# A change to a kernel

A Trainium2 kernel in Tile. Each change is traced through the code before it is run; then its result is given, and at the end why.

## The inputs

From the reference program:

~~~python
D_MODEL = 1024
BATCH = 1
SEQ = 4096
DEPTH = 1
N_MIXERS = 4
N_MEM = 256
MIX_WIDTH = D_MODEL
XATTN_HEADS = 4
XATTN_HEAD_DIM = 64
XATTN_WIDTH = XATTN_HEADS * XATTN_HEAD_DIM
TOK_WIDTH = MIX_WIDTH - XATTN_WIDTH
GMLP_CHUNK = 128
GMLP_HEAD_DIM = 128
GMLP_HEADS = TOK_WIDTH // GMLP_HEAD_DIM
HGRN_HEAD_DIM = 128
HGRN_HEADS = TOK_WIDTH // HGRN_HEAD_DIM
HGRN_CHUNK = 16
POOL_WINDOWS = (2, 4, 8, 16)
POOL_GROUP = TOK_WIDTH // len(POOL_WINDOWS)
LRU_HEAD_DIM = 128
LRU_HEADS = TOK_WIDTH // LRU_HEAD_DIM
CONV_WIDTH = 4
LRU_C = 8.0
ALPHA = (2 * DEPTH) ** 0.25
BETA = (8 * DEPTH) ** -0.25
LN_EPS = 1e-5
RMS_EPS = 1e-6
IN_WIDTH_A = 2 * TOK_WIDTH + XATTN_WIDTH + MIX_WIDTH
IN_WIDTH_B = 3 * TOK_WIDTH + XATTN_WIDTH + MIX_WIDTH
IN_WIDTH_C = TOK_WIDTH + XATTN_WIDTH + MIX_WIDTH
IN_WIDTH_D = TOK_WIDTH + XATTN_WIDTH + MIX_WIDTH
kernel_name = 'hybrid_gmlp_hgrn2_pool_rglru_trunk'
_drawn_inputs = setup_inputs
def setup_inputs(seed: int = 0) -> dict:
    key = jax.random.key(seed)
    ks = jax.random.split(key, 24)
    f32 = jnp.float32
    def nrm(k, shape, scale):
        return jax.random.normal(k, shape, f32) * scale
    nA, nB, nC, nD = n_of_kind(0), n_of_kind(1), n_of_kind(2), n_of_kind(3)
    u = jax.random.uniform(ks[22], (nD, TOK_WIDTH), f32, minval=0.9, maxval=0.999)
    s = u ** (1.0 / LRU_C)
    return {
        'x': nrm(ks[0], (BATCH, SEQ, D_MODEL), 1.0),
        'mem': nrm(ks[1], (BATCH, N_MEM, D_MODEL), 1.0),
        'mem_kv_w': nrm(ks[2], (D_MODEL, 2 * XATTN_WIDTH), D_MODEL ** -0.5),
        'ln_g': 1.0 + nrm(ks[3], (DEPTH, D_MODEL), 0.02),
        'ln_b': nrm(ks[4], (DEPTH, D_MODEL), 0.02),
        'w_out': nrm(ks[5], (DEPTH, MIX_WIDTH, D_MODEL), BETA * MIX_WIDTH ** -0.5),
        'hgrn_lb_logits': 1.0 + nrm(ks[6], (DEPTH, TOK_WIDTH), 0.1),
        'a_w_in': nrm(ks[7], (nA, D_MODEL, IN_WIDTH_A), D_MODEL ** -0.5),
        'a_w_s': nrm(ks[8], (nA, GMLP_HEADS, GMLP_CHUNK, GMLP_CHUNK), GMLP_CHUNK ** -0.5),
        'a_b_s': 1.0 + nrm(ks[9], (nA, GMLP_HEADS, GMLP_CHUNK), 0.02),
        'b_w_in': nrm(ks[10], (nB, D_MODEL, IN_WIDTH_B), D_MODEL ** -0.5),
        'b_norm_g': 1.0 + nrm(ks[11], (nB, TOK_WIDTH), 0.02),
        'c_w_in': nrm(ks[12], (nC, D_MODEL, IN_WIDTH_C), D_MODEL ** -0.5),
        'c_w_pool': nrm(ks[13], (nC, len(POOL_WINDOWS), POOL_GROUP, POOL_GROUP), POOL_GROUP ** -0.5),
        'c_scale': 1.0 + nrm(ks[14], (nC, TOK_WIDTH), 0.02),
        'd_w_in': nrm(ks[15], (nD, D_MODEL, IN_WIDTH_D), D_MODEL ** -0.5),
        'd_conv_w': nrm(ks[16], (nD, CONV_WIDTH, TOK_WIDTH), CONV_WIDTH ** -0.5),
        'd_conv_b': nrm(ks[17], (nD, TOK_WIDTH), 0.02),
        'd_w_gx': nrm(ks[18], (nD, LRU_HEADS, LRU_HEAD_DIM, LRU_HEAD_DIM), LRU_HEAD_DIM ** -0.5),
        'd_b_gx': nrm(ks[19], (nD, LRU_HEADS, LRU_HEAD_DIM), 0.02),
        'd_w_ga': nrm(ks[20], (nD, LRU_HEADS, LRU_HEAD_DIM, LRU_HEAD_DIM), LRU_HEAD_DIM ** -0.5),
        'd_b_ga': nrm(ks[21], (nD, LRU_HEADS, LRU_HEAD_DIM), 0.02),
        'd_a_param': jnp.log(s) - jnp.log1p(-s),
    }
def setup_inputs(seed=0):
    import zlib
    import numpy as np
    out = dict(_drawn_inputs(seed))
    spreads = {}
    factors = {'mem': 3.781, 'mem_kv_w': 3.664, 'ln_g': 3.0, 'ln_b': 2.876, 'a_b_s': 8.0}
    for name, (base, spread) in spreads.items():
        noise = np.random.default_rng([zlib.crc32(name.encode()), seed]).standard_normal(out[name].shape)
        drawn = base * np.exp(spread * noise) if base else spread * noise
        out[name] = __import__('jax').numpy.asarray(drawn.astype(out[name].dtype))
    for name, factor in factors.items():
        out[name] = (out[name] * factor).astype(out[name].dtype)
    return out
~~~

## The kernel

This version passes the check below.

~~~python
from contextlib import ExitStack
import concourse.bass as bass
import concourse.tile as tile
from concourse import mybir
from concourse._compat import with_exitstack
F32 = mybir.dt.float32
F32R = mybir.dt.float32r
AF = mybir.ActivationFunctionType
ALU = mybir.AluOpType
AX = mybir.AxisListType
P = 128
T = 4096
D = 1024
KD = D // P
KH = KD // 2
TOK = 768
XW = 256
NH = 6
HEADS = 4
HD = 64
M = 256
TB = 256
NB = T // TB
EPS = 1e-5
ALPHA = 2.0 ** 0.25
SCALE = HD ** -0.5
WIDTH = (512, 512, 384, 512)
SLICE0 = (0, 4, 8, 11)
SLOT = 4096
@with_exitstack
def trunk_kernel(ctx, tc, xT, x, memT, w_kv, wl, wsT, bsT, ln_g, ln_b, out):
    nc = tc.nc
    const = ctx.enter_context(tc.tile_pool(name="const", bufs=1))
    ringp = ctx.enter_context(tc.tile_pool(name="ringp", bufs=9))
    stagep = ctx.enter_context(tc.tile_pool(name="stagep", bufs=3))
    dram = ctx.enter_context(tc.tile_pool(name="dram", bufs=1, space=bass.MemoryType.DRAM))
    def f(ap):
        return ap.bitcast(F32)
    arena = const.tile([P, 8 * SLOT], F32R, name="arena")
    mhalf = const.tile([P, NH], F32, name="mhalf")
    nc.vector.memset(mhalf, -0.5)
    def ring():
        return ringp.tile([P, 2, KH, P], F32R, name="xc", tag="xc")
    def raw_tile():
        return stagep.tile([P, KH, 2 * P], F32, name="raw", tag="raw", bufs=3)
    def sum_tile():
        return stagep.tile([P, KH, P], F32, name="sums", tag="sums", bufs=3)
    def cs_tile():
        return stagep.tile([P, 512], F32, name="cs", tag="cs", bufs=6)
    def split(hi, lo, src):
        nc.scalar.copy(hi, src)
        nc.vector.tensor_tensor(lo, src, f(hi), op=ALU.subtract)
    def x_parts(r0, r1):
        a11, a21 = r0[:, :, :P], r0[:, :, P:]
        a12, a22 = r1[:, :, :P], r1[:, :, P:]
        s1, s2, s3, s4 = (sum_tile() for _ in range(4))
        tt = nc.gpsimd.tensor_tensor
        yield a11
        tt(s1, a21, a22, op=ALU.add)
        tt(s2, s1, a11, op=ALU.subtract)
        yield s2
        yield s1
        yield a12
        tt(s3, a11, a21, op=ALU.subtract)
        yield s3
        tt(s4, a12, s2, op=ALU.subtract)
        yield s4
        yield a22
    def w_parts(r0, r1):
        b11, b12 = r0[:, :, :P], r0[:, :, P:]
        b21, b22 = r1[:, :, :P], r1[:, :, P:]
        t1, t2, t3, t4 = (sum_tile() for _ in range(4))
        tt = nc.gpsimd.tensor_tensor
        yield b11
        tt(t1, b12, b11, op=ALU.subtract)
        tt(t2, b22, t1, op=ALU.subtract)
        yield t2
        yield t1
        yield b21
        tt(t3, b22, b12, op=ALU.subtract)
        yield t3
        yield b22
        tt(t4, b21, t2, op=ALU.subtract)
        yield t4
    def load_pair(src0, src1):
        r0, r1 = raw_tile(), raw_tile()
        nc.sync.dma_start(r0, src0)
        nc.sync.dma_start(r1, src1)
        return r0, r1
    def parts_of(src, make):
        tiles = []
        for part in make(*load_pair(src[:, :KH, :], src[:, KH:, :])):
            t = ring()
            split(t[:, 0], t[:, 1], part)
            tiles.append(t)
        return tiles
    def view(off, n):
        return arena[:, off:off + 2 * KH * n].rearrange("p (h k n) -> p h k n", h=2, k=KH)
    w_d = [None] + [[dram.tile([P, 2, KH, WIDTH[g]], F32, name=f"wd{g}_{i}") for i in range(7)]
                    for g in range(1, 4)]
    places = [
        [i * SLOT for i in range(7)],
        [7 * SLOT] + [i * SLOT for i in range(6)],
        [6 * SLOT, 6 * SLOT + 3072] + [i * 3072 for i in range(5)],
        [28672 - 4096, 28672, 0, 4096, 8192, 12288 + 4096, 12288 + 8192],
    ]
    places[3] = [24576 - 1024, 28672 - 1024, 0, 4096, 8192, 12288, 16384]
    def first_weights():
        for j in range(WIDTH[0] // P):
            js = slice(j * P, (j + 1) * P)
            for i, part in enumerate(w_parts(*load_pair(wl[SLICE0[0] + j, 0], wl[SLICE0[0] + j, 1]))):
                w = view(places[0][i], WIDTH[0])
                split(w[:, 0, :, js], w[:, 1, :, js], part)
    def prepare_slice(n):
        g = max(i for i in range(4) if SLICE0[i] <= n)
        j = n - SLICE0[g]
        js = slice(j * P, (j + 1) * P)
        for i, part in enumerate(w_parts(*load_pair(wl[n, 0], wl[n, 1]))):
            t = ring()
            split(t[:, 0], t[:, 1], part)
            nc.sync.dma_start(w_d[g][i][:, :, :, js], f(t))
    def weights(g, load=True):
        ws = [view(o, WIDTH[g]) for o in places[g]]
        if load:
            for w, d in zip(ws, w_d[g]):
                nc.sync.dma_start(f(w), d)
        return ws
    def product(acc, t, w, first):
        for k in range(KH):
            for i, (a, b) in enumerate(((0, 0), (0, 1), (1, 0))):
                nc.tensor.matmul(acc, t[:, a, k, :], w[:, b, k, :], start=first and k == 0 and i == 0,
                                 stop=k == KH - 1 and i == 2, skip_group_check=True)
    def gemm(psum, xs, ws, n, done):
        def acc(name):
            return psum.tile([P, 512], F32, name=name, tag="acc")[:, :n]
        def cs():
            return cs_tile()[:, :n]
        ax = acc("accx")
        product(ax, xs[0], ws[0], True)
        s1 = cs()
        nc.scalar.copy(s1, ax)
        aw = acc("accw")
        product(aw, xs[1], ws[1], True)
        u2 = cs()
        nc.vector.tensor_tensor(u2, aw, s1, op=ALU.add)
        aq = acc("accq")
        product(aq, xs[2], ws[2], True)
        s5 = cs()
        nc.scalar.copy(s5, aq)
        nc.gpsimd.tensor_tensor(s5, s5, s1, op=ALU.add)
        product(ax, xs[3], ws[3], False)
        done(0, 0, ax)
        product(aw, xs[4], ws[4], False)
        nc.vector.tensor_tensor(s5, aw, s5, op=ALU.add)
        done(1, 1, s5)
        product(aq, xs[5], ws[5], False)
        nc.vector.tensor_tensor(u2, aq, u2, op=ALU.add)
        done(0, 1, u2)
        product(aw, xs[6], ws[6], False)
        nc.vector.tensor_tensor(s1, aw, s1, op=ALU.add)
        done(1, 0, s1)
    def transposed(dst, src, c):
        nc.vector.transpose(dst[:, :, c, :], src)
    z1_d = [dram.tile([P, 2, TOK], F32, name=f"z1d{b}") for b in range(NB)]
    q_d = [dram.tile([HEADS, P, TB], F32, name=f"qd{b}") for b in range(NB)]
    gx_d = [dram.tile([2, P, TB], F32, name=f"gxd{b}") for b in range(NB)]
    z_d = [dram.tile([KD, P, TB], F32, name=f"zd{b}") for b in range(NB)]
    x_d = [[dram.tile([P, 2, KH, P], F32, name=f"xd{b}_{i}") for i in range(7)] for b in range(NB)]
    p_d = [dram.tile([2 * HEADS, P, TB], F32, name=f"pd{i}") for i in range(2)]
    def scatter(dst, src):
        dv = dst.rearrange("k (j i) (q s) -> q i (k j) s", j=4, q=4)
        for q in range(4):
            nc.sync.dma_start(dv[q], src[q * 32:(q + 1) * 32].rearrange("i j c t -> i j (c t)"))
    for g in range(2):
        with tc.tile_pool(name=f"mix{g}", bufs=1) as pool, \
                tc.tile_pool(name=f"acc{g}", bufs=6, space=bass.MemoryType.PSUM) as psum, \
                tc.tile_pool(name=f"oth{g}", bufs=2, space=bass.MemoryType.PSUM) as psum2:
            bs = pool.tile([P, NH], F32, name="bs")
            wm = pool.tile([P, 2, 3, P], F32R, name="wm")
            if g == 0:
                first_weights()
            nxt = parts_of(xT[0], x_parts)
            ws = weights(g, load=g > 0)
            nc.sync.dma_start(bs, bsT)
            wraw = pool.tile([P, 3, P], F32, name="wraw", tag="vg")
            nc.sync.dma_start(wraw, wsT[:, 3 * g:3 * g + 3, :])
            nc.gpsimd.affine_select(out=wraw, in_=wraw, pattern=[[0, 3], [1, P]], compare_op=ALU.is_ge,
                                    fill=0.0, base=0, channel_multiplier=-1)
            split(wm[:, 0], wm[:, 1], wraw)
            for b in range(NB):
                xs = nxt
                if g == 1:
                    for i, t in enumerate(xs):
                        nc.sync.dma_start(x_d[b][i], f(t))
                if b + 1 < NB:
                    nxt = parts_of(xT[b + 1], x_parts)
                if g == 0 and b % 2 == 1 and b // 2 < 7:
                    prepare_slice(SLICE0[1] + b // 2)
                elif g == 1 and b % 4 == 1:
                    prepare_slice(SLICE0[3] + b // 4)
                vg = pool.tile([P, 3, 2, P], F32, name="vg", tag="vg")
                u = pool.tile([P, 2, 3 * P], F32, name="u", bufs=2)
                if g == 0:
                    qq = pool.tile([P, 2, HEADS, 2, HD], F32, name="qq")
                    qt = pool.tile([P, 16, 2, 32], F32, name="qt")
                else:
                    gt = pool.tile([P, 8, 2, 32], F32, name="gt")
                def done(i, j, ap):
                    if j == 0:
                        nc.scalar.activation(vg[:, :, i, :], ap[:, :3 * P].rearrange("p (g c) -> p g c", g=3),
                                             AF.Gelu_apprx_tanh)
                    else:
                        nc.scalar.activation(u[:, i, :], ap[:, :3 * P], AF.Gelu_apprx_tanh)
                    rest = ap[:, 3 * P:]
                    if g == 0:
                        rest = rest.rearrange("p (h d) -> p h d", h=2)
                        hi, lo = (qq[:, i, 2 * j:2 * j + 2, a, :] for a in range(2))
                        nc.scalar.copy(hi.bitcast(F32R), rest)
                        nc.vector.tensor_tensor(lo.bitcast(F32R), rest, hi, op=ALU.subtract)
                    else:
                        transposed(gt[:, 4 * j:4 * j + 4], rest, i)
                gemm(psum, xs, ws, 512, done)
                if g == 0:
                    for c in range(2):
                        transposed(qt, qq[:, c].rearrange("p h a d -> p (h a d)"), c)
                    dv = q_d[b].rearrange("h (j i) (c q t) -> c q i (h j) t", j=4, c=2, q=4)
                    for c in range(2):
                        for q in range(4):
                            nc.sync.dma_start(dv[c, q], qt[q * 32:(q + 1) * 32, :, c, :])
                else:
                    scatter(gx_d[b], gt)
                st = pool.tile([P, 3, 2, 6], F32, name="st", bufs=2)
                mv = pool.tile([P, 3, 2, 2], F32, name="mv", bufs=2)
                rs = pool.tile([P, 3, 2], F32, name="rs", bufs=2)
                nm = pool.tile([P, 3, 2], F32, name="nm", bufs=2)
                for c in range(2):
                    for h in range(3):
                        nc.vector.bn_stats(st[:, h, c, :], vg[:, h, c, :])
                for c in range(2):
                    for h in range(3):
                        nc.vector.bn_aggr(mv[:, h, c, :], st[:, h, c, :])
                nc.vector.tensor_scalar(rs, mv[:, :, :, 1], EPS, None, op0=ALU.add)
                nc.gpsimd.tensor_tensor(rs, rs, mhalf.rearrange("p (h c) -> p h c", c=2), op=ALU.pow)
                nc.vector.scalar_tensor_tensor(nm, mv[:, :, :, 0], -1.0, rs, op0=ALU.mult, op1=ALU.mult)
                for c in range(2):
                    for h in range(3):
                        nc.scalar.activation(vg[:, h, c, :], vg[:, h, c, :], AF.Identity,
                                             bias=nm[:, h, c:c + 1], scale=rs[:, h, c:c + 1])
                vn = pool.tile([P, 2, 3, 2, P], F32R, name="vn")
                split(vn[:, 0], vn[:, 1], vg)
                for h in range(3):
                    ps = psum2.tile([P, 2, P], F32, name="mixed", tag="oth")
                    for i, (a, v) in enumerate(((0, 0), (0, 1), (1, 0))):
                        nc.tensor.matmul(ps, wm[:, a, h, :], vn[:, v, h, :, :], start=i == 0, stop=i == 2)
                    hs = slice(h * P, (h + 1) * P)
                    nc.vector.scalar_tensor_tensor(u[:, :, hs], ps, bs[:, 3 * g + h:3 * g + h + 1], u[:, :, hs],
                                                   op0=ALU.add, op1=ALU.mult)
                nc.sync.dma_start(z1_d[b][:, :, 3 * g * P:3 * (g + 1) * P], u)
    with tc.tile_pool(name="att", bufs=1) as pool, \
            tc.tile_pool(name="acc2", bufs=5, space=bass.MemoryType.PSUM) as psum, \
            tc.tile_pool(name="oth2", bufs=3, space=bass.MemoryType.PSUM) as psum2:
        base = 5 * 3072
        def region(n):
            nonlocal base
            base += n
            return arena[:, base - n:base]
        kst = region(2048).rearrange("p (a h m) -> p a h m", a=2, h=HEADS)
        vst = region(1024).rearrange("p (a h d) -> p a h d", a=2, h=HEADS)
        pT = region(4096).rearrange("p (a j t) -> p a j t", a=2, j=2 * HEADS)
        qss = [region(1024).rearrange("p (h t) -> p h t", h=HEADS) for _ in range(2)]
        def oth(name):
            return psum2.tile([P, 2, TB], F32, name=name, tag="oth")
        def load_x(b):
            tiles = []
            for d in x_d[b]:
                t = ring()
                nc.sync.dma_start(f(t), d)
                tiles.append(t)
            return tiles
        def memory():
            pk, pv = oth("pk"), oth("pv")
            for h in range(4):
                mr, w0 = raw_tile(), raw_tile()
                mrv = mr[:, :2, :]
                nc.sync.dma_start(mrv, memT[:, 2 * h:2 * h + 2, :])
                wv = w0.rearrange("p (k a) c -> p k (a c)", k=2)
                nc.sync.dma_start(wv, w_kv.rearrange("(k p) c -> p k c", p=P)[:, 2 * h:2 * h + 2, :])
                mt = ring().rearrange("p h k c -> p h (k c)").rearrange("p h (k m) -> p h k m", k=2)
                split(mt[:, 0], mt[:, 1], mrv)
                for kk in range(2):
                    k = 2 * h + kk
                    wt = ring().rearrange("p h k c -> p h (k c)")
                    split(wt[:, 0], wt[:, 1], wv[:, kk, :])
                    for j in range(2):
                        for i, (a, b) in enumerate(((0, 0), (0, 1), (1, 0))):
                            nc.tensor.matmul(pk[:, j, :], wt[:, a, j * P:(j + 1) * P], mt[:, b, kk, :],
                                             start=k == 0 and i == 0 and j == 0, stop=k == KD - 1 and i == 2,
                                             skip_group_check=True)
                    for j in range(2):
                        for i, (a, b) in enumerate(((0, 0), (0, 1), (1, 0))):
                            nc.tensor.matmul(pv[:, j, :], mt[:, a, kk, j * P:(j + 1) * P], wt[:, b, 2 * P:],
                                             start=k == 0 and i == 0 and j == 0, stop=k == KD - 1 and i == 2,
                                             skip_group_check=True)
            for h in range(HEADS):
                hp, j = divmod(h, 2)
                s = slice(j * HD, (j + 1) * HD)
                o = slice((1 - j) * HD, (2 - j) * HD)
                split(kst[s, 0, h], kst[s, 1, h], pk[s, hp, :])
                nc.vector.tensor_copy(kst[o, 0, h], f(kst[s, 0, h]))
                nc.vector.tensor_copy(kst[o, 1, h], f(kst[s, 1, h]))
            for mh in range(2):
                for h in range(HEADS):
                    e = h % 2
                    split(vst[:, mh, h, e * HD:(e + 1) * HD], vst[:, mh, h, (1 - e) * HD:(2 - e) * HD],
                          pv[:, mh, h * HD:(h + 1) * HD])
        def scores(b):
            qs = qss[b % 2]
            nc.sync.dma_start(f(qs), q_d[b].rearrange("h p t -> p h t"))
            pts = [raw_tile().rearrange("p k c -> p (k c)").rearrange("p (j c t) -> p j c t", j=16, c=2)
                   for _ in range(2)]
            for c in range(2):
                for hp in range(2):
                    ps = oth("sc")
                    for e in range(2):
                        for i in range(2):
                            nc.tensor.matmul(ps[:, e, :], qs[:, 2 * hp + e, c * P:(c + 1) * P], kst[:, i, 2 * hp + e, :],
                                             start=i == 0, stop=i == 1)
                    nm = pool.tile([P, 2], F32, name="nm", bufs=2)
                    sm = pool.tile([P, 2], F32, name="sm", bufs=2)
                    nc.vector.tensor_reduce(nm, ps, axis=AX.X, op=ALU.max)
                    nc.vector.tensor_scalar(nm, nm, -SCALE, None, op0=ALU.mult)
                    p = sum_tile().rearrange("p k c -> p (k c)").rearrange("p (h m) -> p h m", h=2)
                    for e in range(2):
                        nc.scalar.activation(p[:, e, :], ps[:, e, :], AF.Exp, bias=nm[:, e:e + 1], scale=SCALE,
                                             accum_out=sm[:, e:e + 1])
                    nc.vector.reciprocal(sm, sm)
                    nc.gpsimd.tensor_tensor(p, p, sm.unsqueeze(2).broadcast_to([P, 2, M]), op=ALU.mult)
                    transposed(pts[hp], p.rearrange("p h m -> p (h m)"), c)
            for hp in range(2):
                scatter(p_d[b % 2][4 * hp:4 * hp + 4], pts[hp])
        def weights_of(b):
            nc.sync.dma_start(f(pT[:, 1]), p_d[b % 2].rearrange("k p t -> p k t"))
            split(pT[:, 0], pT[:, 1], f(pT[:, 1]))
        def attend(b, gx):
            zx = pool.tile([P, 2, TB], F32, name="zx")
            for hp in range(2):
                ps = oth("at")
                for e in range(2):
                    h = 2 * hp + e
                    for i, (mh, a) in enumerate(((0, 0), (0, 1), (1, 0), (1, 1))):
                        nc.tensor.matmul(ps[:, e, :], vst[:, mh, h, :], pT[:, a, 2 * h + mh, :],
                                         start=i == 0, stop=i == 3)
                for e in range(2):
                    s = slice(e * HD, (e + 1) * HD)
                    o = slice((1 - e) * HD, (2 - e) * HD)
                    nc.scalar.copy(zx[s, hp, :], ps[o, e, :])
                    nc.vector.tensor_tensor(zx[s, hp, :], ps[s, e, :], zx[s, hp, :], op=ALU.add)
            nc.vector.tensor_tensor(zx, zx, gx, op=ALU.mult)
            nc.sync.dma_start(z_d[b][NH:].rearrange("k p t -> p k t"), zx)
        memory()
        ws = weights(2)
        nxt = load_x(0)
        scores(0)
        weights_of(0)
        for b in range(NB):
            xs = nxt
            if b + 1 < NB:
                nxt = load_x(b + 1)
            z1 = pool.tile([P, 2, TOK], F32, name="z1", bufs=2)
            nc.sync.dma_start(z1, z1_d[b])
            gx = pool.tile([P, 2, TB], F32, name="gx", bufs=2)
            nc.sync.dma_start(gx, gx_d[b].rearrange("k p t -> p k t"))
            nc.scalar.activation(gx, gx, AF.Silu)
            zt = pool.tile([P, 24, 2, 32], F32, name="zt")
            def done(i, j, ap):
                gate = ap
                if (i, j) == (0, 0):
                    gate = cs_tile()[:, :384]
                nc.scalar.activation(gate, ap, AF.Silu)
                z = z1[:, i, j * 384:(j + 1) * 384]
                nc.gpsimd.tensor_tensor(z, z, gate, op=ALU.mult)
                transposed(zt[:, 12 * j:12 * j + 12], z, i)
            gemm(psum, xs, ws, 384, done)
            scatter(z_d[b][:NH], zt)
            attend(b, gx)
            if b + 1 < NB:
                scores(b + 1)
                weights_of(b + 1)
    with tc.tile_pool(name="fin", bufs=1) as pool, \
            tc.tile_pool(name="acc3", bufs=8, space=bass.MemoryType.PSUM) as psum:
        ws = weights(3)
        nxt = parts_of(z_d[0].rearrange("k p t -> p k t"), x_parts)
        lg = pool.tile([P, D], F32, name="lg")
        lb = pool.tile([P, D], F32, name="lb")
        nc.sync.dma_start(lg, ln_g.partition_broadcast(P))
        nc.sync.dma_start(lb, ln_b.partition_broadcast(P))
        H = D // 2
        for b in range(NB):
            xs = nxt
            if b + 1 < NB:
                nxt = parts_of(z_d[b + 1].rearrange("k p t -> p k t"), x_parts)
            xr = []
            for i in range(2):
                t = pool.tile([P, D], F32, name="xr", bufs=4)
                for a in range(4):
                    r0 = b * TB + (a % 2) * P + (2 * i + a // 2) * 32
                    nc.sync.dma_start(t[a * 32:(a + 1) * 32, :], x[r0:r0 + 32, :])
                nc.scalar.mul(t, t, ALPHA)
                xr.append(t)
            def cs():
                return cs_tile()
            def acc(name):
                return psum.tile([P, 512], F32, name=name, tag="acc")
            st = pool.tile([P, 2, 2, 6], F32, name="st", bufs=2)
            mv = pool.tile([P, 2, 2], F32, name="mv", bufs=2)
            rs = pool.tile([P, 2], F32, name="rs", bufs=2)
            def done(i, j, ap, base):
                r = xr[i][:, j * H:(j + 1) * H]
                nc.vector.tensor_tensor(r, ap, base, op=ALU.add)
                nc.vector.bn_stats(st[:, i, j, :], r)
            def finish(i):
                r = xr[i]
                nc.vector.bn_aggr(mv[:, i, :], st[:, i])
                nc.vector.tensor_scalar(rs[:, i:i + 1], mv[:, i, 1:2], EPS, None, op0=ALU.add)
                nc.gpsimd.tensor_tensor(rs[:, i:i + 1], rs[:, i:i + 1], mhalf[:, :1], op=ALU.pow)
                nc.vector.scalar_tensor_tensor(r, r, mv[:, i, 0:1], lg, op0=ALU.subtract, op1=ALU.mult)
                nc.vector.scalar_tensor_tensor(r, r, rs[:, i:i + 1], lb, op0=ALU.mult, op1=ALU.add)
                for a in range(4):
                    r0 = b * TB + (a % 2) * P + (2 * i + a // 2) * 32
                    nc.sync.dma_start(out[r0:r0 + 32, :], r[a * 32:(a + 1) * 32, :])
            add = nc.gpsimd.tensor_tensor
            ax = acc("accx")
            product(ax, xs[0], ws[0], True)
            s1 = cs()
            nc.scalar.copy(s1, ax)
            b12, b22 = cs(), cs()
            add(b12, s1, xr[0][:, H:], op=ALU.add)
            aw = acc("accw")
            product(aw, xs[1], ws[1], True)
            nc.vector.tensor_tensor(b12, aw, b12, op=ALU.add)
            aq = acc("accq")
            product(aq, xs[2], ws[2], True)
            nc.scalar.copy(b22, aq)
            add(b22, b22, s1, op=ALU.add)
            add(b22, b22, xr[1][:, H:], op=ALU.add)
            add(s1, s1, xr[1][:, :H], op=ALU.add)
            product(ax, xs[3], ws[3], False)
            done(0, 0, ax, xr[0][:, :H])
            product(aw, xs[4], ws[4], False)
            done(1, 1, aw, b22)
            product(aq, xs[5], ws[5], False)
            done(0, 1, aq, b12)
            finish(0)
            product(aw, xs[6], ws[6], False)
            done(1, 0, aw, s1)
            finish(1)
def kernel(**inputs):
    import numpy as np
    import concourse.bacc as bacc
    from concourse.bass_utils import run_bass_kernel_spmd
    x = np.ascontiguousarray(inputs["x"]).reshape(T, D)
    w_in = np.asarray(inputs["a_w_in"])[0]
    w_out = np.asarray(inputs["w_out"])[0]
    u, v, q, g = np.split(w_in, [TOK, 2 * TOK, 2 * TOK + XW], axis=1)
    gx = g[:, TOK:]
    halves = [
        (np.concatenate([v[:, :384], q[:, :P]], 1), np.concatenate([u[:, :384], q[:, P:]], 1)),
        (np.concatenate([v[:, 384:], gx[:, :P]], 1), np.concatenate([u[:, 384:], gx[:, P:]], 1)),
        (g[:, :384], g[:, 384:TOK]),
        (w_out[:, :512], w_out[:, 512:]),
    ]
    slices = []
    for n0, n1 in halves:
        for j in range(n0.shape[1] // P):
            s = np.concatenate([n0[:, j * P:(j + 1) * P], n1[:, j * P:(j + 1) * P]], 1)
            slices.append(s.reshape(2, KH, P, 2 * P).transpose(0, 2, 1, 3))
    arrays = {
        "xT": np.ascontiguousarray(x.reshape(NB, TB, KD, P).transpose(0, 3, 2, 1)),
        "x": x,
        "memT": np.ascontiguousarray(np.asarray(inputs["mem"]).reshape(M, KD, P).transpose(2, 1, 0)),
        "w_kv": np.ascontiguousarray(inputs["mem_kv_w"]),
        "wl": np.ascontiguousarray(np.stack(slices)),
        "wsT": np.ascontiguousarray(np.asarray(inputs["a_w_s"])[0].transpose(2, 0, 1)),
        "bsT": np.ascontiguousarray(np.asarray(inputs["a_b_s"])[0].T),
        "ln_g": np.ascontiguousarray(np.asarray(inputs["ln_g"])[0]),
        "ln_b": np.ascontiguousarray(np.asarray(inputs["ln_b"])[0]),
    }
    nc = bacc.Bacc("TRN2", target_bir_lowering=False, num_devices=1, dynamic_dma_scratch_size=1024)
    args = [nc.dram_tensor(n, a.shape, F32, kind="ExternalInput").ap() for n, a in arrays.items()]
    o = nc.dram_tensor("out", (T, D), F32, kind="ExternalOutput").ap()
    with tile.TileContext(nc, schedule_with_timeline_sim=True) as tc:
        trunk_kernel(tc, *args, o)
    res = run_bass_kernel_spmd(nc, [arrays], core_ids=[0])
    return np.asarray(res.results[0]["out"]).reshape(1, T, D)
~~~

## The check

Each version is built for the chip and then run in the instruction-level simulator with its race detector on. The run must end, and the outputs must be finite and agree with the reference within bounds. A version can fail by a data race, a semaphore race, a deadlock, NaN or inf, wrong values, a read of memory that it has not written, or a refusal by the build. The simulator fills memory that was never written with NaN and refuses most reads of bytes that still belong to an earlier tile. Tile gives a tile its slot at its first write; tiles of one tag take their slots in the order in which the code first writes them, while other ready work may be reordered; a deadlock over slots is found when the kernel is built.

## Change 1, to the kernel above

~~~diff
--- before.py
+++ after.py
@@ -55,14 +55,14 @@
         a12, a22 = r1[:, :, :P], r1[:, :, P:]
         s1, s2, s3, s4 = (sum_tile() for _ in range(4))
         tt = nc.gpsimd.tensor_tensor
-        yield a11
         tt(s1, a21, a22, op=ALU.add)
         tt(s2, s1, a11, op=ALU.subtract)
         yield s2
+        yield a11
         yield s1
-        yield a12
         tt(s3, a11, a21, op=ALU.subtract)
         yield s3
+        yield a12
         tt(s4, a12, s2, op=ALU.subtract)
         yield s4
         yield a22
@@ -71,14 +71,14 @@
         b21, b22 = r1[:, :, :P], r1[:, :, P:]
         t1, t2, t3, t4 = (sum_tile() for _ in range(4))
         tt = nc.gpsimd.tensor_tensor
-        yield b11
         tt(t1, b12, b11, op=ALU.subtract)
         tt(t2, b22, t1, op=ALU.subtract)
         yield t2
+        yield b11
         yield t1
-        yield b21
         tt(t3, b22, b12, op=ALU.subtract)
         yield t3
+        yield b21
         yield b22
         tt(t4, b21, t2, op=ALU.subtract)
         yield t4
@@ -135,12 +135,12 @@
             return psum.tile([P, 512], F32, name=name, tag="acc")[:, :n]
         def cs():
             return cs_tile()[:, :n]
+        aw = acc("accw")
+        product(aw, xs[0], ws[0], True)
         ax = acc("accx")
-        product(ax, xs[0], ws[0], True)
+        product(ax, xs[1], ws[1], True)
         s1 = cs()
         nc.scalar.copy(s1, ax)
-        aw = acc("accw")
-        product(aw, xs[1], ws[1], True)
         u2 = cs()
         nc.vector.tensor_tensor(u2, aw, s1, op=ALU.add)
         aq = acc("accq")
@@ -148,11 +148,11 @@
         s5 = cs()
         nc.scalar.copy(s5, aq)
         nc.gpsimd.tensor_tensor(s5, s5, s1, op=ALU.add)
-        product(ax, xs[3], ws[3], False)
-        done(0, 0, ax)
-        product(aw, xs[4], ws[4], False)
+        product(aw, xs[3], ws[3], False)
         nc.vector.tensor_tensor(s5, aw, s5, op=ALU.add)
         done(1, 1, s5)
+        product(ax, xs[4], ws[4], False)
+        done(0, 0, ax)
         product(aq, xs[5], ws[5], False)
         nc.vector.tensor_tensor(u2, aq, u2, op=ALU.add)
         done(0, 1, u2)
@@ -171,6 +171,51 @@
         dv = dst.rearrange("k (j i) (q s) -> q i (k j) s", j=4, q=4)
         for q in range(4):
             nc.sync.dma_start(dv[q], src[q * 32:(q + 1) * 32].rearrange("i j c t -> i j (c t)"))
+    k_d = [dram.tile([P, HEADS, M], F32, name=f"kd{i}") for i in range(2)]
+    v_d = dram.tile([P, 2, HEADS, P], F32, name="vd")
+    def memory(pool, psum):
+        pk, pv = (psum.tile([P, 2, TB], F32, name=n, tag="acc") for n in ("pk", "pv"))
+        free = arena[:, 6 * SLOT:7 * SLOT].rearrange("p (a n) -> p a n", a=4)
+        kst = [free[:, a].rearrange("p (h m) -> p h m", h=HEADS) for a in range(2)]
+        vst = free[:, 2].rearrange("p (a h d) -> p a h d", a=2, h=HEADS)
+        mts = free[:, 3].rearrange("p (i h m) -> p i h m", i=2, h=2)
+        for h in range(4):
+            mr, w0 = raw_tile(), raw_tile()
+            mrv = mr[:, :2, :]
+            nc.sync.dma_start(mrv, memT[:, 2 * h:2 * h + 2, :])
+            wv = w0.rearrange("p (k a) c -> p k (a c)", k=2)
+            nc.sync.dma_start(wv, w_kv.rearrange("(k p) c -> p k c", p=P)[:, 2 * h:2 * h + 2, :])
+            for kk in range(2):
+                k = 2 * h + kk
+                mt = mts[:, kk]
+                split(mt[:, 0], mt[:, 1], mrv[:, kk, :])
+                wt = pool.tile([P, 2, 2 * M], F32R, name="wt")
+                split(wt[:, 0], wt[:, 1], wv[:, kk, :])
+                for j in range(2):
+                    for i, (a, b) in enumerate(((0, 0), (0, 1), (1, 0))):
+                        nc.tensor.matmul(pk[:, j, :], wt[:, a, j * P:(j + 1) * P], mt[:, b, :],
+                                         start=k == 0 and i == 0 and j == 0, stop=k == KD - 1 and i == 2,
+                                         skip_group_check=True)
+                for j in range(2):
+                    for i, (a, b) in enumerate(((0, 0), (0, 1), (1, 0))):
+                        nc.tensor.matmul(pv[:, j, :], mt[:, a, j * P:(j + 1) * P], wt[:, b, 2 * P:],
+                                         start=k == 0 and i == 0 and j == 0, stop=k == KD - 1 and i == 2,
+                                         skip_group_check=True)
+        for h in range(HEADS):
+            hp, j = divmod(h, 2)
+            s = slice(j * HD, (j + 1) * HD)
+            o = slice((1 - j) * HD, (2 - j) * HD)
+            split(kst[0][s, h], kst[1][s, h], pk[s, hp, :])
+            for t in kst:
+                nc.vector.tensor_copy(t[o, h], f(t[s, h]))
+        for mh in range(2):
+            for h in range(HEADS):
+                e = h % 2
+                split(vst[:, mh, h, e * HD:(e + 1) * HD], vst[:, mh, h, (1 - e) * HD:(2 - e) * HD],
+                      pv[:, mh, h * HD:(h + 1) * HD])
+        for t, d in zip(kst, k_d):
+            nc.sync.dma_start(d, f(t))
+        nc.sync.dma_start(v_d, f(vst))
     for g in range(2):
         with tc.tile_pool(name=f"mix{g}", bufs=1) as pool, \
                 tc.tile_pool(name=f"acc{g}", bufs=6, space=bass.MemoryType.PSUM) as psum, \
@@ -198,6 +243,8 @@
                     prepare_slice(SLICE0[1] + b // 2)
                 elif g == 1 and b % 4 == 1:
                     prepare_slice(SLICE0[3] + b // 4)
+                if g == 1 and b == 3:
+                    memory(pool, psum)
                 vg = pool.tile([P, 3, 2, P], F32, name="vg", tag="vg")
                 u = pool.tile([P, 2, 3 * P], F32, name="u", bufs=2)
                 if g == 0:
@@ -277,42 +324,6 @@
                 nc.sync.dma_start(f(t), d)
                 tiles.append(t)
             return tiles
-        def memory():
-            pk, pv = oth("pk"), oth("pv")
-            for h in range(4):
-                mr, w0 = raw_tile(), raw_tile()
-                mrv = mr[:, :2, :]
-                nc.sync.dma_start(mrv, memT[:, 2 * h:2 * h + 2, :])
-                wv = w0.rearrange("p (k a) c -> p k (a c)", k=2)
-                nc.sync.dma_start(wv, w_kv.rearrange("(k p) c -> p k c", p=P)[:, 2 * h:2 * h + 2, :])
-                mt = ring().rearrange("p h k c -> p h (k c)").rearrange("p h (k m) -> p h k m", k=2)
-                split(mt[:, 0], mt[:, 1], mrv)
-                for kk in range(2):
-                    k = 2 * h + kk
-                    wt = ring().rearrange("p h k c -> p h (k c)")
-                    split(wt[:, 0], wt[:, 1], wv[:, kk, :])
-                    for j in range(2):
-                        for i, (a, b) in enumerate(((0, 0), (0, 1), (1, 0))):
-                            nc.tensor.matmul(pk[:, j, :], wt[:, a, j * P:(j + 1) * P], mt[:, b, kk, :],
-                                             start=k == 0 and i == 0 and j == 0, stop=k == KD - 1 and i == 2,
-                                             skip_group_check=True)
-                    for j in range(2):
-                        for i, (a, b) in enumerate(((0, 0), (0, 1), (1, 0))):
-                            nc.tensor.matmul(pv[:, j, :], mt[:, a, kk, j * P:(j + 1) * P], wt[:, b, 2 * P:],
-                                             start=k == 0 and i == 0 and j == 0, stop=k == KD - 1 and i == 2,
-                                             skip_group_check=True)
-            for h in range(HEADS):
-                hp, j = divmod(h, 2)
-                s = slice(j * HD, (j + 1) * HD)
-                o = slice((1 - j) * HD, (2 - j) * HD)
-                split(kst[s, 0, h], kst[s, 1, h], pk[s, hp, :])
-                nc.vector.tensor_copy(kst[o, 0, h], f(kst[s, 0, h]))
-                nc.vector.tensor_copy(kst[o, 1, h], f(kst[s, 1, h]))
-            for mh in range(2):
-                for h in range(HEADS):
-                    e = h % 2
-                    split(vst[:, mh, h, e * HD:(e + 1) * HD], vst[:, mh, h, (1 - e) * HD:(2 - e) * HD],
-                          pv[:, mh, h * HD:(h + 1) * HD])
         def scores(b):
             qs = qss[b % 2]
             nc.sync.dma_start(f(qs), q_d[b].rearrange("h p t -> p h t"))
@@ -341,7 +352,10 @@
         def weights_of(b):
             nc.sync.dma_start(f(pT[:, 1]), p_d[b % 2].rearrange("k p t -> p k t"))
             split(pT[:, 0], pT[:, 1], f(pT[:, 1]))
-        def attend(b, gx):
+        def attend(b):
+            gx = pool.tile([P, 2, TB], F32, name="gx", bufs=2)
+            nc.sync.dma_start(gx, gx_d[b].rearrange("k p t -> p k t"))
+            nc.scalar.activation(gx, gx, AF.Silu)
             zx = pool.tile([P, 2, TB], F32, name="zx")
             for hp in range(2):
                 ps = oth("at")
@@ -357,20 +371,27 @@
                     nc.vector.tensor_tensor(zx[s, hp, :], ps[s, e, :], zx[s, hp, :], op=ALU.add)
             nc.vector.tensor_tensor(zx, zx, gx, op=ALU.mult)
             nc.sync.dma_start(z_d[b][NH:].rearrange("k p t -> p k t"), zx)
-        memory()
+        def load_z(b):
+            z1 = pool.tile([P, 2, TOK], F32, name="z1", bufs=2)
+            nc.sync.dma_start(z1, z1_d[b])
+            return z1
         ws = weights(2)
-        nxt = load_x(0)
+        nxt = load_x(0), load_z(0)
+        for i in range(2):
+            nc.sync.dma_start(f(kst[:, i]), k_d[i])
+        nc.sync.dma_start(f(vst), v_d)
         scores(0)
         weights_of(0)
+        scores(1)
         for b in range(NB):
-            xs = nxt
+            xs, z1 = nxt
             if b + 1 < NB:
-                nxt = load_x(b + 1)
-            z1 = pool.tile([P, 2, TOK], F32, name="z1", bufs=2)
-            nc.sync.dma_start(z1, z1_d[b])
-            gx = pool.tile([P, 2, TB], F32, name="gx", bufs=2)
-            nc.sync.dma_start(gx, gx_d[b].rearrange("k p t -> p k t"))
-            nc.scalar.activation(gx, gx, AF.Silu)
+                nxt = load_x(b + 1), load_z(b + 1)
+            attend(b)
+            if b + 1 < NB:
+                weights_of(b + 1)
+            if b + 2 < NB:
+                scores(b + 2)
             zt = pool.tile([P, 24, 2, 32], F32, name="zt")
             def done(i, j, ap):
                 gate = ap
@@ -382,10 +403,6 @@
                 transposed(zt[:, 12 * j:12 * j + 12], z, i)
             gemm(psum, xs, ws, 384, done)
             scatter(z_d[b][:NH], zt)
-            attend(b, gx)
-            if b + 1 < NB:
-                scores(b + 1)
-                weights_of(b + 1)
     with tc.tile_pool(name="fin", bufs=1) as pool, \
             tc.tile_pool(name="acc3", bufs=8, space=bass.MemoryType.PSUM) as psum:
         ws = weights(3)
@@ -429,14 +446,14 @@
                     r0 = b * TB + (a % 2) * P + (2 * i + a // 2) * 32
                     nc.sync.dma_start(out[r0:r0 + 32, :], r[a * 32:(a + 1) * 32, :])
             add = nc.gpsimd.tensor_tensor
+            aw = acc("accw")
+            product(aw, xs[0], ws[0], True)
             ax = acc("accx")
-            product(ax, xs[0], ws[0], True)
+            product(ax, xs[1], ws[1], True)
             s1 = cs()
             nc.scalar.copy(s1, ax)
             b12, b22 = cs(), cs()
             add(b12, s1, xr[0][:, H:], op=ALU.add)
-            aw = acc("accw")
-            product(aw, xs[1], ws[1], True)
             nc.vector.tensor_tensor(b12, aw, b12, op=ALU.add)
             aq = acc("accq")
             product(aq, xs[2], ws[2], True)
@@ -444,10 +461,10 @@
             add(b22, b22, s1, op=ALU.add)
             add(b22, b22, xr[1][:, H:], op=ALU.add)
             add(s1, s1, xr[1][:, :H], op=ALU.add)
-            product(ax, xs[3], ws[3], False)
+            product(aw, xs[3], ws[3], False)
+            done(1, 1, aw, b22)
+            product(ax, xs[4], ws[4], False)
             done(0, 0, ax, xr[0][:, :H])
-            product(aw, xs[4], ws[4], False)
-            done(1, 1, aw, b22)
             product(aq, xs[5], ws[5], False)
             done(0, 1, aq, b12)
             finish(0)
~~~

### Trace

1. Hunks in order.
- `x_parts`: yield order becomes s2, a11, s1, s3, a12, s4, a22; tags `sums`, `raw`, `xc`.
- `w_parts`: yield order becomes t2, b11, t1, t3, b21, b22, t4.
- `gemm`, two hunks: indices 0/1 and 3/4 swap between `aw` and `ax`; tag `acc`.
- New `k_d`, `v_d` and `memory(pool, psum)`: `pk`, `pv` on tag `acc`, arena `6 * SLOT:7 * SLOT`, new tile `wt`, tag `raw`.
- `memory` is called at `g == 1 and b == 3`.
- The old `memory` is removed, with its `oth` and `xc` tiles.
- `attend` now loads `gx`.
- `load_z` is new, `kst` and `vst` come from DRAM, and `scores` runs two blocks ahead; `p_d`, `qss`, `pT`, `z1`.
- The old loop tail is removed.
- Final phase, two hunks: the same index swaps.

2. Do the parts still pair up? By index: 0 is s2·t2, 1 is a11·b11, 2 is s1·t1, 3 is s3·t3, 4 is a12·b21, 5 is s4·b22, 6 is a22·t4. `aw` receives 0, 3, 6 and `ax` receives 1, 4, while `aq` receives 2, 5. These are the old sums per accumulator. `u2 = aw + s1` is written before `product(aw, xs[3], ws[3], False)`, so it sees s2·t2 only. `s5 = aw + s5` stands between products 3 and 6. In the final phase `b12` reads `aw` before product 3 and `done(1, 1, aw, b22)` before product 6. Every yielded sum follows its `tt` line. `w_d`, `x_d` and `first_weights` enumerate the same generators, so stored parts follow the new order. The algebra is unchanged.

3. Is arena `6 * SLOT:7 * SLOT` free while g is 1? `places[1]` is `[7 * SLOT] + [i * SLOT for i in range(6)]`, each 2·4·512 = 4096 elements. It covers 0 to 24575 and 28672 to 32767. Elements 24576 to 28671 held `places[0][6]`, last read by the g = 0 products, which precede the new writes in the trace. The next writer is `weights(2)`, at 24576 and 27648, traced after `dma_start(d, f(t))` and `dma_start(v_d, f(vst))`. Tile orders these write-after-read pairs on the tile `arena`. No live weight is overwritten.

4. Shapes in `free`: four pieces of 1024 elements. Each `kst` is 4·256, `vst` is 2·4·128 and `mts` is 2·2·256. `mt[:, b, :]` is [128, 256] and `mt[:, a, j * P:(j + 1) * P]` is [128, 128]. `wt` is [128, 2, 512], so `wt[:, b, 2 * P:]` is 256 wide, matching `pv[:, j, :]`. For h = 0 to 3, `split` writes half `s` and the copies write half `o` of both `kst` tiles. Both 64-column halves of each `vst[:, mh, h]` are written. All bytes sent to `k_d` and `v_d` have a writer. `f(...)` makes both DMA sides F32, so the sync queue casts nothing. PSUM is read only by ScalarE and VectorE, one PSUM input each.

5. PSUM bits. `pk` and `pv` are 2·256·4 = 2048 bytes, one bank each. The Trainium skill, "PSUM — Partial Sum Buffer", states that a first matmul clears the written-bits of its whole bank and that a later one overwrites where the bit is clear. `start=k == 0 and i == 0 and j == 0` clears once; the first j = 1 matmul overwrites, and k = 1 to 7 add. The `start` of `aw`, `ax` and `aq` falls on other live tiles, hence other banks. `pk`, `pv` and three accumulators take 5 of the 6 `acc` slots.

6. Can the call at b = 3 deadlock over slots? Tag `acc` must be first written as `pk`, `pv`, then `aw` of block 3. So `gemm(3)` cannot start until h = 0, kk = 0 of `memory` runs, which needs `mr`, `w0` and `wt`.
- Tag `raw` has 3 slots, in order r0, r1 (block 4 parts), `mr`, `w0`. `b % 4 == 1` is false, so no `prepare_slice` intervenes. `mr` takes the third slot and `w0` needs r0, r1 or `mr` released.
- r1 is read by the split of a22, part 6, which needs a ring slot freed by `gemm(3)`. r1 cannot be the one.
- r0 holds a11 and a21. Its readers are the `tt` for s1, s2 and s3, and the split of a11.
- The ring has 9 slots and `xs` holds 7. Parts 0 (s2) and 1 (a11) take the two left over.
- s1, s2 and s3 take the three `sums` slots. The earlier sums were released when the block 3 parts were split, which needed only `gemm(2)`.
So r0 is released without `gemm(3)`, `w0` loads, `pk` and `pv` are first written, and `aw` may follow. `memory` takes no ring tile, since `mts` is in the arena and `wt` has its own tag. The cycle does not close.

7. Later trips of `memory`. `wt` has one slot and is released after the 12 matmuls of its k. At h = 1 `mr` needs a `raw` slot: the old `mr` frees after two splits, and r1 frees as `gemm(3)` advances. At h = 3 `mts[:, kk]` is rewritten after the h = 2 matmuls, a tracked pair. The block 5 loads queue behind the eight `raw` tiles, none of which depends on them. In `prepare_slice`, t4 needs a `sums` slot, and t2 and t1 are split earlier, as parts 0 and 2.

8. SBUF in bytes per partition. `mix1` gains `wt`, 4096, beside `gt`, 2048, together 6144. `mix0` carries `qq` and `qt`, 4096 each, together 8192, with all other tiles equal. `mix1` remains 2048 below a pool that already fits. The `att` pool has the same tiles and `bufs`.

9. Attention order. `kst` is at 15360 to 17407 and `vst` at 17408 to 18431; `kst[:, i]` is [128, 4, 256] like `k_d[i]`, and both loads are traced before `scores(0)`. The removed block was their only earlier writer, and the DMAs replace it.
- Prologue: `scores(0)` writes `p_d[0]`, `weights_of(0)` reads it, `scores(1)` writes `p_d[1]`.
- b = 0: `attend(0)` reads `pT`, `weights_of(1)` refills it from `p_d[1]`, `scores(2)` rewrites `p_d[0]` and `qss[0]`.
- b = 7: `attend(7)`, `weights_of(8)` from `p_d[0]`, written by `scores(8)` at b = 6, then `scores(9)` into `p_d[1]`.
- b = 14: `weights_of(15)` and no `scores`. b = 15: `attend(15)` only.
Each buffer is consumed before its rewrite.

10. Attention slots. `z1` has 2: at trip b, `load_z(b + 1)` needs the slot of block b − 1, released by the `transposed` reads of the previous `gemm`. `attend` and `scores` use `oth`, `raw`, `sums`, `gx` and `zx`, none of which `gemm` must free. `load_x(b + 1)` fills two ring slots and the rest as `gemm(b)` proceeds. `attend` writes `z_d[b][NH:]` and `scatter` writes `z_d[b][:NH]`, disjoint ranges.

11. Weighing. The pairing, the arena ranges, the PSUM flags, the space and the buffer rotation all close. The riskiest new access is the first write of `pk` on tag `acc` ahead of `gemm(3)`, which hangs on a `raw` slot for `w0`. It is closed by `yield a11` standing second, within the two spare ring slots, and by `bufs=3` on `sums`, which lets `tt(s3, a11, a21, ...)` finish with r0. The forecast is a pass, with a slot deadlock at build as the remaining possibility.

Verdict before the run: it passes the check (chance of passing: 86 in 100).

### Result

The version passed the check. It also gave the right result on a Trainium2 chip.

## Why change 1 passed

A near version deadlocked:

~~~text
DeadlockException: Deadlock detected!
Tile xc_4583 (needed by I-4584, InstTensorCopy from kernel.py::51) is waiting for a slot of tag 'xc' (without tag= or offset=, a tile's tag is its name) of pool 'ringp' (bufs=9); all of that tag's slots are held by xc_4381, xc_4384, xc_4387, xc_4391, xc_4394, xc_4398, xc_4401, xc_4577, xc_4580.
Tile sums_4574 (needed by I-4593, InstTensorTensor from kernel.py::66) is waiting for a slot of tag 'sums' (without tag= or offset=, a tile's tag is its name) of pool 'stagep' (bufs=3); all of that tag's slots are held by sums_4571, sums_4572, sums_4573.
[cut]
~~~

From that version to this one (the hunks that bear on the fault; one other is left out):

~~~diff
--- before.py
+++ after.py
@@ -174,6 +174,10 @@
     k_d = [dram.tile([P, HEADS, M], F32, name=f"kd{i}") for i in range(2)]
     v_d = dram.tile([P, 2, HEADS, P], F32, name="vd")
-    def memory(psum):
+    def memory(pool, psum):
         pk, pv = (psum.tile([P, 2, TB], F32, name=n, tag="acc") for n in ("pk", "pv"))
+        free = arena[:, 6 * SLOT:7 * SLOT].rearrange("p (a n) -> p a n", a=4)
+        kst = [free[:, a].rearrange("p (h m) -> p h m", h=HEADS) for a in range(2)]
+        vst = free[:, 2].rearrange("p (a h d) -> p a h d", a=2, h=HEADS)
+        mts = free[:, 3].rearrange("p (i h m) -> p i h m", i=2, h=2)
         for h in range(4):
             mr, w0 = raw_tile(), raw_tile()
@@ -182,22 +186,20 @@
             wv = w0.rearrange("p (k a) c -> p k (a c)", k=2)
             nc.sync.dma_start(wv, w_kv.rearrange("(k p) c -> p k c", p=P)[:, 2 * h:2 * h + 2, :])
-            mt = ring().rearrange("p h k c -> p h (k c)").rearrange("p h (k m) -> p h k m", k=2)
-            split(mt[:, 0], mt[:, 1], mrv)
             for kk in range(2):
                 k = 2 * h + kk
-                wt = ring().rearrange("p h k c -> p h (k c)")
+                mt = mts[:, kk]
+                split(mt[:, 0], mt[:, 1], mrv[:, kk, :])
+                wt = pool.tile([P, 2, 2 * M], F32R, name="wt")
                 split(wt[:, 0], wt[:, 1], wv[:, kk, :])
                 for j in range(2):
                     for i, (a, b) in enumerate(((0, 0), (0, 1), (1, 0))):
-                        nc.tensor.matmul(pk[:, j, :], wt[:, a, j * P:(j + 1) * P], mt[:, b, kk, :],
+                        nc.tensor.matmul(pk[:, j, :], wt[:, a, j * P:(j + 1) * P], mt[:, b, :],
                                          start=k == 0 and i == 0 and j == 0, stop=k == KD - 1 and i == 2,
                                          skip_group_check=True)
                 for j in range(2):
                     for i, (a, b) in enumerate(((0, 0), (0, 1), (1, 0))):
-                        nc.tensor.matmul(pv[:, j, :], mt[:, a, kk, j * P:(j + 1) * P], wt[:, b, 2 * P:],
+                        nc.tensor.matmul(pv[:, j, :], mt[:, a, j * P:(j + 1) * P], wt[:, b, 2 * P:],
                                          start=k == 0 and i == 0 and j == 0, stop=k == KD - 1 and i == 2,
                                          skip_group_check=True)
-        kst = [ring().rearrange("p a k c -> p (a k c)").rearrange("p (h m) -> p h m", h=HEADS) for _ in range(2)]
-        vst = ring().rearrange("p a k c -> p (a k c)").rearrange("p (a h d) -> p a h d", a=2, h=HEADS)
         for h in range(HEADS):
             hp, j = divmod(h, 2)
~~~

The danger is the call of `memory` at `g == 1 and b == 3`. The rule comes from the check, not from a skill page: tiles of one tag are first written in code order. So `pk` and `pv` on tag `acc` precede `aw` of block 3, and their first matmuls must not need anything that only `gemm` of block 3 frees.

The near version took `mt = ring()` and `wt = ring()`, which queue on `xc` behind the seven parts of block 4. The message shows all 9 slots held: seven tiles, xc_4381 to xc_4401, likely `xs`, plus xc_4577 and xc_4580, likely parts 0 and 1. xc_4583, likely part 2, waits, and sums_4574, likely s4, waits behind three held sums. No tile of `xs` is released before `product` has read it. `product` waits for `pk`, which waits for `mt`, which waits for parts 2 to 6. The printed message does not show the `acc` link, which follows from the code.

Here `mt = mts[:, kk]` lies in arena elements 24576 to 28671, unused by `places[1]`, and `wt` has its own tag. `w0` can get r0's `raw` slot, since r0's readers need only the two spare ring slots and three `sums` slots. The original kernel also used `ring()` there, but called `memory()` before `load_x(0)` and on tag `oth`.

The trace in hindsight. Step 6 decided it: it set up the order `pk`, `pv`, `aw` and closed the cycle with "`memory` takes no ring tile". The near version's message matches its counts: seven plus two `xc` holders, three `sums` holders. Step 11 put the weight on the `raw` slot for `w0`; the near run shows the ring was the tag that broke. Step 7's `sums` check closes through t1 or t3, since `tt(t4, b21, t2, ...)` still reads t2. Step 3 took Tile's ordering of ranges within `arena` as given; the race detector found no fault. The build settles the slot deadlock left open in step 11.

To carry over. When a block is moved into a pipelined loop and shares a tag with the loop's consumer, list every tag its first instruction needs. Check that none of those slots is queued behind prefetched tiles that only that consumer can release.
